# A change to a kernel

A Trainium2 kernel in Tile for eight cores. Each change is traced through the code before it is run; then its result is given, and at the end why.

## The inputs

From the reference program:

~~~python
D_MODEL = 1024
BATCH = 1
SEQ = 2048
DEPTH = 1
CHUNK = 64
QBLOCK = 128
EPS = 1e-6
NEG_INF = -1e30
DA_HEADS = 4
DA_QK_DIM = 64
DA_V_DIM = 128
DA_WIDTH = DA_HEADS * DA_V_DIM
GDN_HEADS = 4
GDN_K_DIM = 128
GDN_V_DIM = 128
GDN_WIDTH = GDN_HEADS * GDN_V_DIM
CONV_K = 4
GDN_CONV_DIM = 2 * GDN_HEADS * GDN_K_DIM + GDN_HEADS * GDN_V_DIM
N_BRANCH = 2
N_GROUPS = 4
EXPERTS_PER_GROUP = 8
N_EXPERTS = N_GROUPS * EXPERTS_PER_GROUP
TOP_K = 2
D_EXPERT = 512
MOE_BLOCK = 128
IN_SPLITS = [DA_HEADS * 2 * DA_QK_DIM, DA_HEADS * 2 * DA_QK_DIM, DA_HEADS * DA_V_DIM,
             GDN_HEADS * GDN_K_DIM, GDN_HEADS * GDN_K_DIM, GDN_HEADS * GDN_V_DIM, GDN_HEADS * GDN_V_DIM,
             GDN_HEADS, GDN_HEADS, N_BRANCH * D_MODEL]
D_IN = sum(IN_SPLITS)
kernel_name = 'hybrid_diffattn_gdn_hmoe_adaln'
~~~

The reference program's inputs, by name, type and shape, before any split over the cores:

~~~text
x: bfloat16 [1, 2048, 1024]
c: bfloat16 [1, 1024]
w_ada: bfloat16 [1, 1024, 6144]
b_ada: bfloat16 [1, 6144]
norm1_gain: bfloat16 [1, 1024]
w_in: bfloat16 [1, 1024, 5640]
da_q_norm: bfloat16 [1, 64]
da_k_norm: bfloat16 [1, 64]
da_lambda_q1: bfloat16 [1, 64]
da_lambda_k1: bfloat16 [1, 64]
da_lambda_q2: bfloat16 [1, 64]
da_lambda_k2: bfloat16 [1, 64]
da_out_norm: bfloat16 [1, 128]
gdn_conv: bfloat16 [1, 4, 1536]
gdn_a_log: bfloat16 [1, 4]
gdn_dt_bias: bfloat16 [1, 4]
gdn_out_norm: bfloat16 [1, 128]
w_branch_a: bfloat16 [1, 512, 1024]
w_branch_b: bfloat16 [1, 512, 1024]
w_out: bfloat16 [1, 1024, 1024]
norm2_gain: bfloat16 [1, 1024]
w_group: bfloat16 [1, 1024, 4]
b_group: bfloat16 [1, 4]
w_router: bfloat16 [1, 1024, 32]
b_router: bfloat16 [1, 32]
w1: bfloat16 [1, 32, 1024, 512]
w3: bfloat16 [1, 32, 1024, 512]
w2: bfloat16 [1, 32, 512, 1024]
~~~

## The kernel

This version passes the check below. Parts that the changes do not touch are left out, as marked.

~~~python
import math
import numpy as np
import ml_dtypes
import concourse.bass as bass
from concourse import mybir
from concourse.kernels.custom_comms import mesh
F = mybir.dt.float32
H = mybir.dt.float16
FR = mybir.dt.float32r
B = mybir.dt.bfloat16
I32 = mybir.dt.int32
U32 = mybir.dt.uint32
ACT = mybir.ActivationFunctionType
OP = mybir.AluOpType
AX = mybir.AxisListType
G8 = [list(range(8))]
EPS = 1e-6
# ... lines 18 to 20 left out
def _consts():
# ... lines 22 to 33 left out
    jj, ii = i[:, None], i[None, :]
# ... lines 35 to 50 left out
        row = np.ones((8, 512), np.float32)
# ... lines 52 to 63 left out
def kernel(tc, ins, outs):
    nc = tc.nc
    dbg = {o.name: o for o in outs[1:]}
    V, S, T, P = nc.vector, nc.scalar, nc.tensor, nc.gpsimd
    pid = nc.partition_id()
# ... lines 69 to 78 left out
    with es:
        pc = es.enter_context(tc.sbuf_pool(name="pc", bufs=1))
        ps = es.enter_context(tc.psum_pool(name="ps", bufs=1))
        def psum(shape, dt=F, tag="mm", name="pst"):
            return ps.tile(shape, dt, tag=tag, bufs={"mm": 4, "tp": 2, "at": 2}[tag], name=name)
        rows = pc.tile([96, 128], B, name="rows")
# ... lines 85 to 94 left out
        for hh in range(2):
# ... lines 96 to 100 left out
        xo = pc.tile([128, 2, 1024], B, name="xo")
# ... lines 102 to 112 left out
        ident = cst[:, 0:128]
# ... lines 114 to 116 left out
        identh = pc.tile([128, 128], H, name="identh")
# ... lines 118 to 125 left out
        def rsq(dst, src, eps):
            V.tensor_scalar(dst, src, eps, None, OP.add)
            P.tensor_tensor(dst, dst, negh[0:dst.shape[0], :].to_broadcast(list(dst.shape)), OP.pow)
        cols = pc.tile([128, 96], F, name="cols")
        pcol = psum([128, 96], B, tag="tp")
        T.transpose(pcol[:, 0:22], rows[0:22, :], identb[0:22, 0:22])
        V.tensor_copy(cols[:, 0:22], pcol[:, 0:22])
        pcol = psum([128, 96], B, tag="tp")
        T.transpose(pcol[:], rows[:], identb[0:96, 0:96])
        V.tensor_copy(cols[:, 22:96], pcol[:, 22:96])
        conv_c = lambda t, j: cols[:, 30 + t * 12 + j:31 + t * 12 + j]
        V.tensor_scalar(cols[:, 78:79], cols[:, 78:79], 0.8, None, OP.mult)
        V.tensor_scalar(cols[64:128, 80:81], cols[64:128, 80:81], 8.0, None, OP.mult)
        modc = pc.tile([128, 48], F, name="modc")
        th = pm.tile([128, 8], F, name="th")
        S.activation(th[:], cols[:, 0:8], ACT.Tanh, scale=0.5)
        sc = pm.tile([128, 8], F, name="sc")
        V.scalar_tensor_tensor(sc[:], th[:], 1.0, cols[:, 0:8], OP.add, OP.mult)
        V.tensor_scalar(sc[:], sc[:], 0.5, None, OP.mult)
        s2 = pm.tile([128, 8, 2], B, name="s2")
        V.tensor_copy(s2[:, :, 0], sc[:])
        V.tensor_tensor(s2[:, :, 1], sc[:], s2[:, :, 0], OP.subtract)
        pmod = psum([128, 12], tag="tp")
# ... lines 149 to 156 left out
        V.tensor_tensor(m6[:], m6[:], cols[:, 8:14], OP.add)
        m8 = pm.tile([128, 8, 6], F, name="m8")
        mesh.tile_mesh_allgather_device(tc, m8[:], m6[:], "R P F -> S P R F", replica_groups=G8)
        V.tensor_copy(modc[:], m8[:].rearrange("p r j -> p (r j)"))
        A1 = pc.tile([128, 8], F, name="A1")
        V.scalar_tensor_tensor(A1[:], modc[:, 8:16], 1.0, cols[:, 14:22], OP.add, OP.mult)
        V.tensor_scalar(A1[:], A1[:], 32.0, None, OP.mult)
        A2 = pc.tile([128, 8], F, name="A2")
        es_r = ExitStack()
        recv = es_r.enter_context(tc.sbuf_pool(name="recv", bufs=1))
        RA = recv.tile([97, 8, 512], FR, name="RA")
# ... lines 168 to 174 stand in the diff
        hT = pw.tile([128, 8, 2, 132], H, name="hT")
        def xnorm(dst, src, n):
            junk = pm.tile([128, 1024], F, tag="junk", bufs=1, name="junk")
            ss = pm.tile([128, 1], F, tag="ss", bufs=3, name="ss")
            S.activation(junk[0:n, :], src, ACT.Square, accum_out=ss[0:n, :])
            rsq(ss[0:n, :], ss[0:n, :], 1024 * EPS)
            S.activation(dst, src, ACT.Copy, scale=ss[0:n, 0:1])
        xn = pm.tile([128, 2, 1024], F, name="xn")
        xhn = pm.tile([8, 1024], F, name="xhn")
        for t in range(2):
            xnorm(xn[:, t, :], xo[:, t, :], 128)
        xnorm(xhn[:], xh[:], 8)
        pth = psum([128, 8, 8], tag="at")
        for k in range(8):
            T.transpose(pth[:, k, :], xhn[:, k * 128:(k + 1) * 128], ident[0:8, 0:8])
        for k2 in range(4):
            pt = psum([128, 2, 2, 128], tag="mm")
            for dk in range(2):
                k = 2 * k2 + dk
                for t in range(2):
                    T.transpose(pt[:, dk, t, :], xn[:, t, k * 128:(k + 1) * 128], ident)
            for dk in range(2):
                k = 2 * k2 + dk
                if dk:
                    V.tensor_scalar(hT[:, k, :, 4:132], pt[:, dk, :, :], A1[:, k:k + 1], modc[:, k:k + 1], OP.mult, OP.add)
                else:
                    S.activation(hT[:, k, :, 4:132], pt[:, dk, :, :], ACT.Identity, scale=A1[:, k:k + 1], bias=modc[:, k:k + 1])
        for k in range(8):
            V.tensor_scalar(hT[:, k, :, 0:4], pth[:, k, :].rearrange("p (t c) -> p t c", t=2), A1[:, k:k + 1], modc[:, k:k + 1], OP.mult, OP.add)
        V.tensor_scalar(hT[:, :, 0, 0:4], hT[:, :, 0, 0:4], misc[:, 0:1], None, OP.mult)
        V.scalar_tensor_tensor(A2[:], modc[:, 32:40], 1.0, cols[:, 22:30], OP.add, OP.mult)
        V.tensor_scalar(A2[:], A2[:], 32.0, None, OP.mult)
        es_m.close()
        es_o = ExitStack()
        pC = es_o.enter_context(tc.sbuf_pool(name="pC", bufs=1, side="right"))
        recvC = pC.tile([128, 8, 384], H, name="recvC")
        wa = pC.tile([128, 4, 1024], B, name="wa")
        wbb = pC.tile([128, 4, 1024], B, name="wbb")
        wo = pC.tile([128, 8, 1024], B, name="wo")
# ... lines 214 to 220 stand in the diff
        def tokmm(wf, n, t):
            pq = psum([128, 512], tag="mm")
            for k in range(8):
                T.matmul(pq[:, 0:n], hT[:, k, t, 4:132], wf[:, k, 0:n], start=(k == 0), stop=(k == 7))
            return pq
        sendB = psnd.tile([128, 8, 512], H, tag="send", name="sendB")
        sendG = psnd.tile([128, 8, 2], F, name="sendG")
        for sec in range(3):
            wf = load_cols(1536 + sec * 512)
            if sec < 2:
                psc = psum([128, 4, 2, 2], tag="tp")
                si4 = pw.tile([128, 4, 256], F, tag="si4", bufs=2, name="si4")
            for hd in range(4):
                j = sec * 4 + hd
                pq = psum([128, 2, 132], tag="mm")
                for k in range(8):
                    T.matmul(pq[:], wf[:, k, hd * 128:(hd + 1) * 128], hT[:, k, :, :], start=(k == 0), stop=(k == 7))
                y = pw.tile([128, 2, 128], F, tag="y", bufs=2, name="y")
                S.activation(y[:], pq[:, :, 1:129], ACT.Copy, scale=conv_c(0, j))
                for tap in range(1, 4):
                    V.scalar_tensor_tensor(y[:], pq[:, :, 1 + tap:129 + tap], conv_c(tap, j), y[:], OP.mult, OP.add)
                tt = pw.tile([128, 256], F, tag="tt", bufs=2, name="tt")
                yf = y[:].rearrange("p t f -> p (t f)")
                S.activation(tt[:], yf, ACT.Tanh, scale=0.5)
                if sec < 2:
                    V.scalar_tensor_tensor(si4[:, hd, :], tt[:], 1.0, yf, OP.add, OP.mult)
                    sq = pw.tile([128, 256], FR, tag="sq", bufs=2, name="sq")
                    S.activation(sq[:], si4[:, hd, :], ACT.Square)
                    for t in range(2):
                        T.matmul(psc[:, hd, t, :], sq[:, t * 128:(t + 1) * 128], ones2r[:], start=True, stop=True)
                else:
                    sv = pw.tile([128, 256], H, tag="sv", bufs=2, name="sv")
                    V.scalar_tensor_tensor(sv[:], tt[:], 1.0, yf, OP.add, OP.mult)
                    pt = psum([128, 2, 128], H, tag="tp")
                    for t in range(2):
                        T.transpose(pt[:, t, :], sv[:, t * 128:t * 128 + 128], identh[:])
                    S.mul(sendB[:, 2 * hd:2 * hd + 2, 384:512], pt[:], 0.5)
            if sec < 2:
                rq = pw.tile([128, 8], F, tag="rq", bufs=2, name="rq")
# ... lines 260 to 262 left out
                for hd in range(4):
# ... lines 264 to 267 left out
                    dst = sendB[:, 2 * hd:2 * hd + 2, sec * 128:sec * 128 + 128]
                    V.scalar_tensor_tensor(dst, si4[:, hd, :].rearrange("p (t f) -> p t f", t=2), (128.0 ** -0.5) if sec == 0 else 1.0, pr_[:], OP.mult, OP.mult)
                    if sec == 1:
                        pt = psum([128, 2, 128], H, tag="tp")
# ... lines 272 to 274 left out
        wf = load_cols(3584, 8)
# ... lines 276 to 306 left out
        wf = load_cols(1024)
        for t in range(2):
            pq = tokmm(wf, 512, t)
            src = pq[:].rearrange("p (h d) -> p h d", d=128)
            dst = sv4[:, :, t, 0:128].rearrange("p (h m) d -> p h m d", m=2)
# ... lines 312 to 319 left out
        for g in range(2):
            raw4 = pw.tile([128, 4, 256], F, tag="si4", bufs=2, name="raw4")
            psc = psum([128, 4, 2, 2], tag="tp")
            for s in range(4):
# ... lines 324 to 328 left out
                sq = pw.tile([128, 256], FR, tag="sq", bufs=2, name="sq")
# ... lines 330 to 347 left out
        wf = load_cols(3072)
        for t in range(2):
            pq = tokmm(wf, 512, t)
            tt = pw.tile([128, 512], F, tag="tz", bufs=2, name="tz")
            S.activation(tt[:], pq[:], ACT.Tanh, scale=0.5)
            V.scalar_tensor_tensor(zt[:, t, :], tt[:], 1.0, pq[:], OP.add, OP.mult)
        P.tensor_scalar(zt[:], zt[:], 0.5, None, OP.mult)
        for c in range(4):
            wf = load_cols(3592 + c * 512)
            for t in range(2):
                pq = tokmm(wf, 512, t)
                tt = pw.tile([128, 512], F, tag="tz", bufs=2, name="tz")
                S.activation(tt[:], pq[:], ACT.Tanh, scale=0.5)
                V.tensor_scalar(gt[:, t, c * 512:(c + 1) * 512], tt[:], 0.5, 0.5, OP.mult, OP.add)
        es_w.close()
        for wt_, nm_, kk in ((wa, "w_branch_a", 4), (wbb, "w_branch_b", 4), (wo, "w_out", 8)):
            nc.sync.dma_start(wt_[:], ins[nm_][0].rearrange("(k p) f -> p k f", p=128))
        d_y = [nc.dram_tensor("d_y%d" % c, [2048, 512], B) for c in range(2)]
        d_yr = [nc.dram_tensor("d_yr%d" % c, [2048, 512], B) for c in range(2)]
        zr = pc.tile([128, 512], B, name="zr")
        V.memset(zr[:], 0.0)
        for c in range(2):
            for hh in range(2):
                nc.sync.dma_start(d_y[c][hh * 1024:(hh + 1) * 1024, :].rearrange("(c p) f -> p c f", p=128), zr[:].unsqueeze(1).to_broadcast([128, 8, 512]))
        nlam = pc.tile([128, 1], F, name="nlam")
        with tc.sbuf_pool(name="plam", bufs=1) as pl:
            lt = pl.tile([128, 4, 64], B, name="lt")
            for n, nm in enumerate(("da_lambda_q1", "da_lambda_k1", "da_lambda_q2", "da_lambda_k2")):
                nc.sync.dma_start(lt[:, n, :], ins[nm][0, :].partition_broadcast(128))
# ... lines 377 to 379 left out
            V.tensor_reduce(sm[:], pr[:], AX.X, OP.add)
            ex = pl.tile([128, 2], F, name="ex")
            S.activation(ex[:], sm[:], ACT.Exp)
            V.tensor_tensor(nlam[:], ex[:, 1:2], ex[:, 0:1], OP.subtract)
            V.tensor_scalar(nlam[:], nlam[:], -0.2, None, OP.add)
        if "d_RA" in dbg:
            nc.sync.dma_start(dbg["d_RA"][:, :, :], RA[0:64].bitcast(F))
            nc.sync.dma_start(dbg["d_RV"][:, :, :], RV[:])
            nc.sync.dma_start(dbg["d_RB"][:, :, :], RB[:])
            nc.sync.dma_start(dbg["d_RG"][:, :, :], RG[:])
# ... lines 390 to 395 stand in the diff
        tri, blk = cst[:, 128:256], cst[:, 256:384]
        hm = [cst[:, 640:641], cst[:, 641:642]]
        be, gg = RG[:, :, 0], RG[:, :, 1]
        gcl = pg.tile([128, 16], F, name="gcl")
        gc, gl = gcl[:, 0:8], gcl[:, 8:16]
        onesf = pg.tile([128, 128], F, name="onesf")
        V.memset(onesf[:], 1.0)
        gh = pg.tile([128, 2, 8], F, name="gh")
        for a in range(2):
            V.tensor_scalar(gh[:, a, :], gg, hm[a], None, OP.mult)
        ggc = pg.tile([128, 8], F, name="ggc")
        V.tensor_copy(ggc[:], gg)
        p1 = psum([128, 32], tag="tp")
# ... lines 409 to 411 left out
        egl = pg.tile([128, 2, 8], F, name="egl")
        V.tensor_copy(gcl[:], p1[:, 0:16])
        S.activation(egl[:].rearrange("p a t -> p (a t)"), p1[:, 16:32], ACT.Exp)
# ... lines 415 to 421 left out
        V.tensor_tensor(kdx[:], gl, gc, OP.subtract)
        S.activation(kdx[:], kdx[:], ACT.Exp)
        QD = pg.tile([128, 8, 128], FR, name="QD")
        KV = pg.tile([128, 8, 256], FR, name="KV")
        QK = pg.tile([128, 8, 128], FR, name="QK")
        kd = pg.tile([128, 8, 128], FR, name="kd")
        TT = pg.tile([128, 8, 128], FR, name="TT")
# ... lines 429 to 431 left out
        Tm = pg2.tile([128, 8, 128], FR, name="Tm")
        P.tensor_copy(Tm[:], ident.unsqueeze(1).to_broadcast([128, 8, 128]))
        P.tensor_copy(TT[:], ident.unsqueeze(1).to_broadcast([128, 8, 128]))
        bc = lambda col: col.to_broadcast([128, 128])
        for t in range(8):
            pgc = psum([128, 384], tag="mm")
            T.matmul(pgc[:, 0:128], bc(gcl[:, t:t + 1]), ident, start=True, stop=True)
            T.matmul(pgc[:, 128:256], bc(gcl[:, t:t + 1]), ident, start=True, stop=False)
            T.matmul(pgc[:, 128:256], identb, csb[:, 128:256], start=False, stop=True)
            T.matmul(pgc[:, 256:384], bc(RG[:, t, 0:1]), ident, start=True, stop=True)
# ... lines 442 to 445 left out
            pk = psum([128, 256], tag="mm")
            T.matmul(pk[:, 0:128], RB[:, t, 128:256], RB[:, t, 128:256], start=True, stop=True)
            T.matmul(pk[:, 128:256], RB[:, t, 128:256], RB[:, t, 0:128], start=True, stop=True)
            V.tensor_tensor(QK[:, t, :], pk[:, 128:256], DT[:], OP.mult)
            V.tensor_tensor(DT[:], DT[:], pgc[:, 256:384], OP.mult)
            V.tensor_tensor(LT[:, t, :], pk[:, 0:128], DT[:], OP.mult)
            P.tensor_tensor(QD[:, t, :], RB[:, t, 0:128], er[:], OP.mult)
            P.tensor_scalar(kd[:, t, :], RB[:, t, 256:384], kdx[:, t:t + 1], None, OP.mult)
            P.tensor_scalar(KV[:, t, 0:128], RB[:, t, 256:384], bex[:, t:t + 1], None, OP.mult)
            P.tensor_scalar(KV[:, t, 128:256], RB[:, t, 384:512], RG[:, t, 0:1], None, OP.mult)
        for n in range(6):
            for q4 in range(2):
                sl4 = slice(q4 * 4, q4 * 4 + 4)
                LM = pg2.tile([128, 4, 128], FR, tag="LM", bufs=2, name="LM")
                P.tensor_tensor(LM[:], LT[:, sl4, :], csb[:, 256 + n * 128:384 + n * 128].unsqueeze(1).to_broadcast([128, 4, 128]), OP.mult)
                px_ = psum([128, 4, 128], tag="mm")
                for a in range(4):
                    T.matmul(px_[:, a, :], LM[:, a, :], Tm[:, q4 * 4 + a, :], start=True, stop=True)
                X = pg2.tile([128, 4, 128], FR, tag="X", bufs=2, name="X")
                S.copy(X[:], px_[:])
                py = psum([128, 4, 128], tag="mm")
                for a in range(4):
                    T.matmul(py[:, a, :], X[:, a, :], TT[:, q4 * 4 + a, :], start=True, stop=True)
                if n < 5:
                    pz = psum([128, 4, 128], tag="mm")
                    for a in range(4):
                        T.matmul(pz[:, a, :], TT[:, q4 * 4 + a, :], X[:, a, :], start=True, stop=True)
                    V.tensor_tensor(Tm[:, sl4, :], Tm[:, sl4, :].bitcast(F), pz[:], OP.subtract)
                V.tensor_tensor(TT[:, sl4, :], TT[:, sl4, :].bitcast(F), py[:], OP.subtract)
# ... lines 475 to 497 stand in the diff
            V.tensor_tensor(QD[:, t, :], QD[:, t, :].bitcast(F), pA[:, 2, :], OP.subtract)
        V.memset(St[:, 0, 0:128].bitcast(F), 0.0)
        V.tensor_copy(St[:, 0, 128:256], identb)
# ... lines 501 to 507 stand in the diff
        for t in range(8):
            pG = psum([128, 128], tag="mm")
            for a in range(2):
                T.matmul(pG[:, a * 64:a * 64 + 64], St[:, 2 * t + a, 128:256], QD[:, t, a * 64:a * 64 + 64], start=True, stop=True)
            S.copy(G[:, t, :], pG[:])
            po = psum([128, 2, 128], tag="mm")
            T.matmul(po[:], QK[:, t, :], uu[:, t, :].unsqueeze(1).to_broadcast([128, 2, 128]), start=True, stop=False)
            T.matmul(po[:], QD[:, t, :], St[:, 2 * t:2 * t + 2, 0:128], start=False, stop=True)
            S.copy(sendC[0:64, t, 256:384], po[0:64, 0, :])
            S.copy(sendC[64:128, t, 256:384], po[64:128, 1, :])
        Sin = pg3.tile([128, 128], FR, name="Sin")
        V.tensor_scalar(Sin[:], SE[:, bass.ds((pid // 2) * 2, 1), :].rearrange("p o f -> p (o f)"), misc[:, 5:6], None, OP.mult)
        for t in range(8):
# ... lines 521 to 526 stand in the diff
            am = pt_.tile([128, 256], B, name="am")
            nc.sync.dma_start(am[:], d_cm[bass.ds(pid, 1), :, :].rearrange("o p f -> p (o f)"))
            mx = pt_.tile([128, 16, 4], F, name="mx")
            nm = pt_.tile([128, 16], F, name="nm")
            V.memset(mx[:], -3e38)
            def grp(n, off, c, m):
                t, r0 = c // 2, (c % 2) * 4
                return RA[0:n, r0:r0 + m, off + t * 128:off + t * 128 + 128]
            for g in range(4):
                for i in range(4 * g, 4 * g + 4):
                    for c in range(g + 1):
                        m = 4 if c < g else i - 4 * g + 1
                        n = m * 128
                        pq = psum([128, 512], tag="at")
# ... lines 541 to 544 left out
                        V.tensor_reduce(mx[:, i, c:c + 1], pq[:, 0:n], AX.X, OP.max)
                    V.tensor_reduce(nm[:, i:i + 1], mx[:, i, :], AX.X, OP.max, negate=True)
                ptr = psum([4, 128], tag="at")
                T.transpose(ptr[:], nm[:, 4 * g:4 * g + 4], ident)
                nr = pt_.tile([4, 128], FR, tag="nr", bufs=2, name="nr")
# ... lines 550 to 552 left out
                for kt in range(4 * g + 4):
                    d = max(0, kt - 4 * g)
                    pq = psum([128, 512], tag="at")
# ... lines 556 to 559 left out
                    e = pt_.tile([128, 512], H, tag="PT%d" % (kt % 16), bufs=1, name="PT")
                    S.activation(e[:, d * 128:512], pq[:, d * 128:512], ACT.Exp)
                    PT.append(e)
                for rr_ in range(4):
                    i = 4 * g + rr_
                    po = psum([128, 130], tag="at")
# ... lines 566 to 575 left out
        if "d_C" in dbg:
            nc.sync.dma_start(dbg["d_C"][:, :, :], recvC[:])
        if "stop2" in dbg:
            return
        rall = pc.tile([128, 8, 8], F, name="rall")
# ... lines 581 to 587 stand in the diff
        d_oall = [nc.dram_tensor("d_oall%d" % c, [2048, 512], B) for c in range(2)]
        pwm = es.enter_context(tc.sbuf_pool(name="pwm", bufs=1))
        gate_ = pwm.tile([128, 2], H, name="gate_")
        nc.sync.dma_start(gate_[:, 0:2], recvC[:, 7, 382:384])
        w1 = pwm.tile([128, 32, 512], B, name="w1")
        w3 = pwm.tile([128, 32, 512], B, name="w3")
        for j in range(4):
# ... lines 595 to 693 stand in the diff
                S.activation(sm[:, 4:8], lg[:, 32:36], ACT.Exp, bias=sm[:, 1:2], accum_out=sm[:, 2:3])
                V.reciprocal(sm[:, 3:4], sm[:, 2:3])
                V.tensor_scalar(sm[:, 8:12], lg[:, 32:36], sm[:, 0:1], None, OP.is_equal)
                V.tensor_scalar(sm[:, 8:12], sm[:, 8:12], 1e30, -1e30, OP.mult, OP.add)
                V.tensor_tensor(lg[:, 0:32].rearrange("p (g e) -> p g e", e=8), lg[:, 0:32].rearrange("p (g e) -> p g e", e=8), sm[:, 8:12].unsqueeze(2).to_broadcast([128, 4, 8]), OP.add)
                v8 = po_.tile([128, 8], F, tag="v8", bufs=2, name="v8")
                i8 = po_.tile([128, 8], U32, tag="i8", bufs=2, name="i8")
                V.max(v8[:], lg[:, 0:32])
                V.max_index(i8[:], v8[:], lg[:, 0:32])
                V.tensor_copy(pay[:, t, 0:2], i8[:, 0:2])
                V.tensor_tensor(sm[:, 4:5], v8[:, 1:2], v8[:, 0:1], OP.subtract)
# ... lines 705 to 709 left out
                e7 = po_.tile([128, 2], U32, tag="e7", bufs=2, name="e7")
# ... lines 711 to 713 left out
            pidx = po_.tile([128, 1], F, name="pidx")
            V.tensor_copy(pidx[:], csb[:, 1168:1169])
            V.tensor_scalar(gxf[:], gxf[:], pidx[:, 0:1], None, OP.add)
            V.tensor_copy(gidx[:], gxf[:])
            mesh.tile_mesh_allgather_device(tc, rall[:], pay[:].rearrange("p t f -> p (t f)"), "R P F -> S P R F", replica_groups=G8)
        es_o.close()
        if "d_x1" in dbg:
            nc.sync.dma_start(dbg["d_x1"][:, :, :], x1[:])
# ... lines 722 to 734 stand in the diff
            wt = pe.tile([128, 16], F, name="wt")
            V.memset(wt[:], 0.0)
            for j in range(4):
                ev = misc[:, 1 + j:2 + j]
                V.tensor_scalar(M4[:, j, :], rl[:, :, 0], ev, None, OP.is_equal)
                V.tensor_scalar(tmpm[:], rl[:, :, 1], ev, None, OP.is_equal)
                for msk, wcol in ((M4[:, j, :], 2), (tmpm[:], 3)):
                    tw = pe.tile([128, 16], F, tag="tw", bufs=2, name="tw")
                    V.tensor_tensor(tw[:], msk, rl[:, :, wcol], OP.mult)
# ... lines 744 to 747 left out
            pp = psum([128, 128], tag="mm")
# ... lines 749 to 762 left out
            V.tensor_tensor(cmpt[:], inc[:, :, 15:16].to_broadcast([128, 4, 16]), thr[:].unsqueeze(1).to_broadcast([128, 4, 16]), OP.is_gt)
            V.tensor_reduce(nblk[:], cmpt[:], AX.X, OP.add)
# ... lines 765 to 769 left out
            V.tensor_tensor(bst[:], bend[:], nblk[:], OP.subtract)
# ... lines 771 to 786 left out
            bei = pe.tile([128, 24], I32, name="bei")
# ... lines 788 to 812 left out
            fx = pe.tile([128, 4, 20], F, name="fx")
            V.scalar_tensor_tensor(fx[:, 0, :], sl[:, :, 1], 128.0, sl[:, :, 2], OP.mult, OP.add)
            V.scalar_tensor_tensor(fx[:, 1, :], sl[:, :, 0], 128.0, sl[:, :, 2], OP.mult, OP.add)
            V.tensor_scalar(fx[:, 3, :], sl[:, :, 5], -4096.0, 4096.0, OP.mult, OP.add)
            V.tensor_tensor(fx[:, 1, :], fx[:, 1, :], fx[:, 3, :], OP.add)
            V.tensor_tensor(fx[:, 2, :], sl[:, :, 3], sl[:, :, 4], OP.add)
            ix = pe.tile([128, 2, 20], U32, name="ix")
            V.tensor_copy(ix[:], fx[:, 0:2, :])
            def gather(gcol, tag="xg", bufs=NB):
                xg = pe.tile([128, 1024], B, tag=tag, bufs=bufs, name="xg")
                P.indirect_dma_start(out=xg[:], out_offset=None, in_=d_hall[:, :], in_offset=bass.IndirectOffsetOnAxis(ap=gcol, axis=0))
                return xg
            def up(xg, ev):
                xT = pe.tile([128, 8, 128], B, tag="xT", bufs=2, name="xT")
                pt = psum([128, 8, 128], B, tag="tp")
                for k in range(8):
                    T.transpose(pt[:, k, :], xg[:, k * 128:(k + 1) * 128], identb)
                for k in range(8):
                    if k % 2:
                        V.tensor_scalar(xT[:, k, :], pt[:, k, :], A2[:, k:k + 1], modc[:, 24 + k:25 + k], OP.mult, OP.add)
                    else:
                        S.activation(xT[:, k, :], pt[:, k, :], ACT.Identity, scale=A2[:, k:k + 1], bias=modc[:, 24 + k:25 + k])
                p1 = psum([128, 512], tag="mm")
                p3 = psum([128, 512], tag="mm")
                for k in range(8):
                    T.matmul(p1[:], xT[:, k, :], w1[:, bass.ds(ev * 8 + k, 1), :].rearrange("p o f -> p (o f)"), start=(k == 0), stop=(k == 7))
                for k in range(8):
                    T.matmul(p3[:], xT[:, k, :], w3[:, bass.ds(ev * 8 + k, 1), :].rearrange("p o f -> p (o f)"), start=(k == 0), stop=(k == 7))
                th = pe.tile([128, 512], F, tag="th", bufs=2, name="th")
                S.activation(th[:], p1[:], ACT.Silu)
                hid = pe.tile([128, 512], B, tag="hid", bufs=2, name="hid")
                V.tensor_tensor(hid[:], th[:], p3[:], OP.mult)
                return hid
            def turn(hid, tag="hT2", bufs=NB):
                pt2 = psum([128, 4, 128], B, tag="tp")
                for k in range(4):
                    T.transpose(pt2[:, k, :], hid[:, k * 128:(k + 1) * 128], identb)
# ... lines 850 to 863 stand in the diff
                evs.append(load_ev(bei[0:1, b:b + 1]))
                hid = up(xgs[b], evs[b])
                if prev is not None:
# ... lines 867 to 885 stand in the diff
                    yb = pe.tile([128, 512], B, tag="yb", bufs=2, name="yb")
                    for n, yy in ((0, ya), (1, yb)):
                        P.indirect_dma_start(out=yy[:], out_offset=None, in_=d_yr[c][:, :], in_offset=bass.IndirectOffsetOnAxis(ap=gidx[:, 2 * t + n:2 * t + n + 1], axis=0))
                    ys = pe.tile([128, 512], F, tag="ys", bufs=2, name="ys")
                    cs = slice(c * 512, (c + 1) * 512)
                    V.tensor_tensor(ys[:], ya[:], yb[:], OP.add)
                    V.tensor_tensor(ys[:], ys[:], g2b[:, cs], OP.mult)
                    ob_ = pe.tile([128, 512], B, tag="ob_", bufs=2, name="ob_")
                    V.tensor_tensor(ob_[:], ys[:], x1[:, t, cs], OP.add)
# ... lines 895 to 898 left out
~~~

## The check

Each version is built for the chip and then run in the instruction-level simulator with its race detector on. The run must end, and the outputs must be finite and agree with the reference within bounds. A version can fail by a data race, a semaphore race, a deadlock, NaN or inf, wrong values, a read of memory that it has not written, or a refusal by the build. The simulator fills memory that was never written with NaN and refuses most reads of bytes that still belong to an earlier tile. Tile gives a tile its slot at its first write; tiles of one tag take their slots in the order in which the code first writes them, while other ready work may be reordered; a deadlock over slots is found when the kernel is built.

## Change 1, to the kernel above

~~~diff
--- before.py
+++ after.py
@@ -168,7 +168,7 @@
         RV = recv.tile([128, 8, 260], H, name="RV")
         RB = recv.tile([128, 8, 512], H, name="RB")
         RG = recv.tile([128, 8, 2], F, name="RG")
-        zt = pc.tile([128, 2, 512], F, name="zt")
+        zt = pc.tile([128, 2, 512], H, name="zt")
         gt = pc.tile([128, 2, 2048], H, name="gt")
         es_w = ExitStack()
         pw = es_w.enter_context(tc.sbuf_pool(name="pw", bufs=1))
@@ -214,7 +214,7 @@
         es_s = ExitStack()
         psnd = es_s.enter_context(tc.sbuf_pool(name="psnd", bufs=1, side="right"))
         def load_cols(c0, n=512):
-            wf = pw.tile([128, 8, 512], B, tag="wf", bufs=6, name="wf")
+            wf = pw.tile([128, 8, 512], B, tag="wf", bufs=5, name="wf")
             for hh in range(2):
                 nc.sync.dma_start(wf[:, hh * 4:hh * 4 + 4, 0:n], w_in[hh * 512:(hh + 1) * 512, c0:c0 + n].rearrange("(k p) f -> p k f", p=128))
             return wf
@@ -390,6 +390,30 @@
             nc.sync.dma_start(dbg["d_z"][:, :, :], zt[:])
         if "stop1" in dbg:
             return
+        g2b = pc.tile([128, 1024], F, name="g2b")
+        g1b = pC.tile([128, 1024], F, name="g1b")
+        wr = pC.tile([128, 8, 36], B, name="wr")
+        nc.sync.dma_start(wr[:, :, 0:32], ins["w_router"][0].rearrange("(k p) f -> p k f", p=128))
+        nc.sync.dma_start(wr[:, :, 32:36], ins["w_group"][0].rearrange("(k p) f -> p k f", p=128))
+        rb = pC.tile([128, 36], B, name="rb")
+        nc.sync.dma_start(rb[:, 0:32], ins["b_router"][0, :].partition_broadcast(128))
+        nc.sync.dma_start(rb[:, 32:36], ins["b_group"][0, :].partition_broadcast(128))
+        wrf = pC.tile([128, 8, 36], F, name="wrf")
+        rbf = pC.tile([128, 36], F, name="rbf")
+        def prepare():
+            for dst, c0 in ((g1b, 16), (g2b, 40)):
+                for hh in range(2):
+                    pb = psum([128, 512], tag="tp")
+                    for k in range(4):
+                        T.matmul(pb[:, k * 128:(k + 1) * 128], modc[:, c0 + hh * 4 + k:c0 + hh * 4 + k + 1].to_broadcast([128, 128]), ident, start=True, stop=True)
+                    S.copy(dst[:, hh * 512:(hh + 1) * 512], pb[:])
+            P.tensor_copy(wrf[:], wr[:])
+            pb = psum([128, 36], tag="tp")
+            for k in range(8):
+                T.matmul(pb[:], modc[:, 24 + k:25 + k].to_broadcast([128, 128]), wrf[:, k, :], start=(k == 0), stop=(k == 7))
+            V.tensor_tensor(rbf[:], pb[:], rb[:], OP.add)
+            for k in range(8):
+                P.tensor_scalar(wrf[:, k, :], wrf[:, k, :], A2[:, k:k + 1], None, OP.mult)
         sendC = psnd.tile([128, 8, 384], H, tag="send", name="sendC")
         es_g = ExitStack()
         pg = es_g.enter_context(tc.sbuf_pool(name="pg", bufs=1, side="right"))
@@ -475,23 +499,18 @@
         es_g2.close()
         pg3 = es_g2.enter_context(tc.sbuf_pool(name="pg3", bufs=1, side="right"))
         uu = pg3.tile([128, 8, 128], FR, name="uu")
-        uh = pg3.tile([128, 8, 2, 128], FR, name="uh")
         AT = pg3.tile([128, 16, 128], FR, name="AT")
         G = pg3.tile([128, 8, 128], FR, name="G")
         St = pg3.tile([128, 17, 256], FR, name="St")
         for t in range(8):
             pu = psum([128, 256], tag="mm")
             T.matmul(pu[:], TT[:, t, :], KV[:, t, :], start=True, stop=True)
-            w2 = pg3.tile([128, 2, 128], FR, tag="w2", bufs=2, name="w2")
             wf_ = pg3.tile([128, 128], FR, tag="wf_", bufs=2, name="wf_")
             S.copy(wf_[:], pu[:, 0:128])
             S.copy(uu[:, t, :], pu[:, 128:256])
-            for a in range(2):
-                V.tensor_scalar(w2[:, a, :], pu[:, 0:128], hm[a], None, OP.mult)
-                V.tensor_scalar(uh[:, t, a, :], pu[:, 128:256], hm[a], None, OP.mult)
             pA = psum([128, 3, 128], tag="mm")
             for a in range(2):
-                T.matmul(pA[:, a, :], w2[:, a, :], kd[:, t, :], start=True, stop=True)
+                T.matmul(pA[:, a, :], wf_[a * 64:a * 64 + 64, :], kd[a * 64:a * 64 + 64, t, :], start=True, stop=True)
             T.matmul(pA[:, 2, :], wf_[:], QK[:, t, :], start=True, stop=True)
             for a in range(2):
                 V.scalar_tensor_tensor(AT[:, 2 * t + a, :], ident, egl[:, a, t:t + 1], pA[:, a, :], OP.mult, OP.subtract)
@@ -501,7 +520,7 @@
         for c in range(16):
             pS = psum([128, 256], tag="tp")
             T.matmul(pS[:], AT[:, c, :], St[:, c, :], start=True, stop=False)
-            T.matmul(pS[:, 0:128], kd[:, c // 2, :], uh[:, c // 2, c % 2, :], start=False, stop=True)
+            T.matmul(pS[:, 0:128], kd[c % 2 * 64:c % 2 * 64 + 64, c // 2, :], uu[c % 2 * 64:c % 2 * 64 + 64, c // 2, :], start=False, stop=True)
             V.tensor_copy(St[:, c + 1, :], pS[:])
         SE = pg3.tile([128, 8, 128], F, name="SE")
         mesh.tile_mesh_allgather_device(tc, SE[:], St[:, 16, 0:128].bitcast(F), "R P F -> S P R F", replica_groups=G8)
@@ -521,6 +540,7 @@
             pf_ = psum([128, 128], tag="tp")
             T.matmul(pf_[:], G[:, t, :], Sin[:], start=True, stop=True)
             V.tensor_tensor(sendC[:, t, 256:384], sendC[:, t, 256:384], pf_[:], OP.add)
+        prepare()
         qs = lambda n, i: RA[0:n, i % 8, (i // 8) * 128:(i // 8) * 128 + 128]
         ks = lambda n, i: RA[0:n, i % 8, 256 + (i // 8) * 128:384 + (i // 8) * 128]
         with tc.sbuf_pool(name="pat", bufs=1) as pt_:
@@ -581,7 +601,6 @@
         gidx = pc.tile([128, 4], U32, name="gidx")
         px1 = es.enter_context(tc.sbuf_pool(name="px1", bufs=1))
         x1 = px1.tile([128, 2, 1024], F, name="x1")
-        g2b = px1.tile([128, 1024], F, name="g2b")
         d_h = [nc.dram_tensor("d_h%d" % t, [128, 1024], B) for t in range(2)]
         d_hall = nc.dram_tensor("d_hall", [2048, 1024], B)
         d_o = [nc.dram_tensor("d_o%d" % c, [256, 512], B) for c in range(2)]
@@ -595,99 +614,85 @@
             nc.sync.dma_start(w1[:, j * 8:(j + 1) * 8, :], ins["w1"][0, bass.ds(pid + 8 * j, 1), :, :].rearrange("o (k p) f -> p (o k) f", p=128))
             nc.sync.dma_start(w3[:, j * 8:(j + 1) * 8, :], ins["w3"][0, bass.ds(pid + 8 * j, 1), :, :].rearrange("o (k p) f -> p (o k) f", p=128))
         with tc.sbuf_pool(name="po", bufs=1, side="right") as po_:
-            g1b = po_.tile([128, 1024], F, name="g1b")
-            for dst, c0 in ((g1b, 16), (g2b, 40)):
-                for hh in range(2):
-                    pb = psum([128, 512], tag="mm")
-                    for k in range(4):
-                        T.matmul(pb[:, k * 128:(k + 1) * 128], modc[:, c0 + hh * 4 + k:c0 + hh * 4 + k + 1].to_broadcast([128, 128]), ident, start=True, stop=True)
-                    V.tensor_copy(dst[:, hh * 512:(hh + 1) * 512], pb[:])
-            wr = po_.tile([128, 8, 36], B, name="wr")
-            nc.scalar.dma_start(wr[:, :, 0:32], ins["w_router"][0].rearrange("(k p) f -> p k f", p=128))
-            nc.scalar.dma_start(wr[:, :, 32:36], ins["w_group"][0].rearrange("(k p) f -> p k f", p=128))
-            wrf = po_.tile([128, 8, 36], F, name="wrf")
-            V.tensor_copy(wrf[:], wr[:])
-            rb = po_.tile([128, 36], B, name="rb")
-            nc.scalar.dma_start(rb[:, 0:32], ins["b_router"][0, :].partition_broadcast(128))
-            nc.scalar.dma_start(rb[:, 32:36], ins["b_group"][0, :].partition_broadcast(128))
             oaT = po_.tile([128, 4, 256], H, name="oaT")
             obT = po_.tile([128, 4, 256], H, name="obT")
             rv = recvC[:].rearrange("p (h m) f -> p h m f", m=2)
             for t in range(2):
                 oa = po_.tile([128, 4, 128], F, tag="oa", bufs=2, name="oa")
                 V.scalar_tensor_tensor(oa[:], rv[:, :, 1, t * 128:t * 128 + 128], nlam[:, 0:1], rv[:, :, 0, t * 128:t * 128 + 128], OP.mult, OP.add)
-                ob = po_.tile([128, 4, 128], F, tag="ob", bufs=2, name="ob")
-                V.tensor_copy(ob[:], rv[:, :, t, 256:384])
+                ob = rv[:, :, t, 256:384]
                 ss = po_.tile([128, 8], F, tag="ss8", bufs=2, name="ss8")
-                sq = po_.tile([128, 8, 128], F, tag="sq8", bufs=1, name="sq8")
-                V.tensor_scalar(sq[:, 0:4, :], oa[:], 1.84e19, -1.84e19, OP.min, OP.max)
-                V.scalar_tensor_tensor(sq[:, 0:4, :], sq[:, 0:4, :], 1.0 / 128, sq[:, 0:4, :], OP.mult, OP.mult)
-                V.scalar_tensor_tensor(sq[:, 4:8, :], ob[:], 1.0 / 128, ob[:], OP.mult, OP.mult)
-                V.tensor_reduce(ss[:], sq[:], AX.X, OP.add)
+                sq = po_.tile([128, 4, 128], F, tag="sq8", bufs=2, name="sq8")
+                jk = po_.tile([128, 128], F, tag="jk", bufs=2, name="jk")
+                V.tensor_scalar(sq[:], oa[:], 1.84e19, -1.84e19, OP.min, OP.max)
+                for h in range(4):
+                    S.activation(jk[:], ob[:, h, :], ACT.Square, scale=128.0 ** -0.5, accum_out=ss[:, 4 + h:5 + h])
+                for h in range(4):
+                    S.activation(jk[:], sq[:, h, :], ACT.Square, scale=128.0 ** -0.5, accum_out=ss[:, h:h + 1])
                 fin = po_.tile([128, 8], F, tag="fin", bufs=2, name="fin")
                 V.tensor_scalar(fin[:], ss[:], 2.645e36, None, OP.is_lt)
                 rsq(ss[:], ss[:], EPS)
                 V.tensor_tensor(ss[:], ss[:], fin[:], OP.mult)
-                V.tensor_tensor(oa[:], oa[:], ss[:, 0:4].unsqueeze(2).to_broadcast([128, 4, 128]), OP.mult)
-                V.tensor_tensor(ob[:], ob[:], ss[:, 4:8].unsqueeze(2).to_broadcast([128, 4, 128]), OP.mult)
-                V.tensor_tensor(ob[:], ob[:], zt[:, t, :].rearrange("p (h d) -> p h d", d=128), OP.mult)
-                for src, dst, gcol in ((oa, oaT, 78), (ob, obT, 79)):
-                    pt = psum([128, 4, 128], tag="tp")
+                oah = po_.tile([128, 4, 128], H, tag="oah", bufs=2, name="oah")
+                obh = po_.tile([128, 4, 128], H, tag="obh", bufs=2, name="obh")
+                zv = zt[:, t, :].rearrange("p (h d) -> p h d", d=128)
+                for h in range(4):
+                    V.scalar_tensor_tensor(obh[:, h, :], ob[:, h, :], ss[:, 4 + h:5 + h], zv[:, h, :], OP.mult, OP.mult)
+                    V.tensor_scalar(oah[:, h, :], oa[:, h, :], ss[:, h:h + 1], None, OP.mult)
+                for src, dst, gcol in ((oah, oaT, 78), (obh, obT, 79)):
+                    pt = psum([128, 4, 128], H, tag="tp")
                     for h in range(4):
-                        T.transpose(pt[:, h, :], src[:, h, :], ident)
-                    V.tensor_scalar(dst[:, :, t * 128:(t + 1) * 128], pt[:], cols[:, gcol:gcol + 1], None, OP.mult)
+                        T.transpose(pt[:, h, :], src[:, h, :], identh[:])
+                    S.activation(dst[:, :, t * 128:(t + 1) * 128], pt[:], ACT.Copy, scale=cols[:, gcol:gcol + 1])
             mT = po_.tile([128, 8, 256], H, name="mT")
-            for t in range(2):
-                mg = po_.tile([128, 1024], H, tag="mg", bufs=2, name="mg")
-                for c in range(2):
-                    pa_ = psum([128, 512], tag="mm")
-                    pb = psum([128, 512], tag="mm")
-                    for k in range(4):
-                        T.matmul(pa_[:], oaT[:, k, t * 128:(t + 1) * 128], wa[:, k, c * 512:(c + 1) * 512], start=(k == 0), stop=(k == 3))
-                    for k in range(4):
-                        T.matmul(pb[:], obT[:, k, t * 128:(t + 1) * 128], wbb[:, k, c * 512:(c + 1) * 512], start=(k == 0), stop=(k == 3))
-                    tmp = po_.tile([128, 512], F, tag="tmp", bufs=2, name="tmp")
-                    V.tensor_tensor(mg[:, c * 512:(c + 1) * 512], gt[:, t, c * 512:(c + 1) * 512], pa_[:], OP.mult)
-                    V.tensor_tensor(tmp[:], gt[:, t, 1024 + c * 512:1536 + c * 512], pb[:], OP.mult)
-                    V.tensor_tensor(mg[:, c * 512:(c + 1) * 512], mg[:, c * 512:(c + 1) * 512], tmp[:], OP.add)
-                for hh in range(2):
-                    pt = psum([128, 4, 128], H, tag="tp")
-                    for k in range(4):
-                        T.transpose(pt[:, k, :], mg[:, (hh * 4 + k) * 128:(hh * 4 + k + 1) * 128], identh[:])
-                    S.copy(mT[:, hh * 4:hh * 4 + 4, t * 128:(t + 1) * 128], pt[:])
-            h2T = po_.tile([128, 8, 256], F, name="h2T")
+            x1r = po_.tile([128, 2, 8, 128], F, name="x1r")
             xb = po_.tile([128, 2, 1024], B, name="xb")
             pay = po_.tile([128, 2, 4], F, name="pay")
             gxf = po_.tile([128, 4], F, name="gxf")
             for t in range(2):
+                ma = po_.tile([128, 2, 1024], H, tag="ma", bufs=2, name="ma")
                 for c in range(2):
+                    cs = slice(c * 512, (c + 1) * 512)
+                    pa_ = psum([128, 512], tag="mm")
+                    pb = psum([128, 512], tag="mm")
+                    for k in range(4):
+                        T.matmul(pa_[:], oaT[:, k, t * 128:(t + 1) * 128], wa[:, k, cs], start=(k == 0), stop=(k == 3))
+                    for k in range(4):
+                        T.matmul(pb[:], obT[:, k, t * 128:(t + 1) * 128], wbb[:, k, cs], start=(k == 0), stop=(k == 3))
+                    V.tensor_tensor(ma[:, 0, cs], gt[:, t, cs], pa_[:], OP.mult)
+                    V.tensor_tensor(ma[:, 1, cs], gt[:, t, 1024 + c * 512:1536 + c * 512], pb[:], OP.mult)
+                for hh in range(2):
+                    pt = psum([128, 4, 128], tag="tp")
+                    for k in range(4):
+                        ks_ = slice((hh * 4 + k) * 128, (hh * 4 + k + 1) * 128)
+                        for n in range(2):
+                            T.matmul(pt[:, k, :], ma[:, n, ks_], identh[:], start=(n == 0), stop=(n == 1))
+                    S.copy(mT[:, hh * 4:hh * 4 + 4, t * 128:(t + 1) * 128], pt[:])
+                for c in range(2):
+                    cs = slice(c * 512, (c + 1) * 512)
                     pm_ = psum([128, 512], tag="mm")
                     for k in range(8):
-                        T.matmul(pm_[:], mT[:, k, t * 128:(t + 1) * 128], wo[:, k, c * 512:(c + 1) * 512], start=(k == 0), stop=(k == 7))
-                    cs = slice(c * 512, (c + 1) * 512)
-                    V.tensor_tensor(x1[:, t, cs], pm_[:], g1b[:, cs], OP.mult)
-                    V.tensor_tensor(x1[:, t, cs], x1[:, t, cs], xo[:, t, cs], OP.add)
+                        T.matmul(pm_[:], mT[:, k, t * 128:(t + 1) * 128], wo[:, k, cs], start=(k == 0), stop=(k == 7))
+                    tg = po_.tile([128, 512], F, tag="tg", bufs=2, name="tg")
+                    V.tensor_tensor(tg[:], pm_[:], g1b[:, cs], OP.mult)
+                    P.tensor_tensor(x1[:, t, cs], tg[:], xo[:, t, cs], OP.add)
                 junk = po_.tile([128, 1024], B, tag="junk2", bufs=2, name="junk2")
-                ss = po_.tile([128, 1], F, tag="ssx", bufs=2, name="ssx")
-                S.activation(junk[:], x1[:, t, :], ACT.Square, accum_out=ss[:])
-                rsq(ss[:], ss[:], 1024 * EPS)
-                xn2 = po_.tile([128, 1024], F, tag="xn2", bufs=1, name="xn2")
-                S.activation(xn2[:], x1[:, t, :], ACT.Copy, scale=ss[:, 0:1])
-                V.tensor_copy(xb[:, t, :], xn2[:])
+                ssx = po_.tile([128, 1], F, tag="ssx", bufs=2, name="ssx")
+                S.activation(junk[:], x1[:, t, :], ACT.Square, accum_out=ssx[:])
+                rsq(ssx[:], ssx[:], 1024 * EPS)
+                S.activation(xb[:, t, :], x1[:, t, :], ACT.Copy, scale=ssx[:, 0:1])
                 nc.sync.dma_start(d_h[t][:, :], xb[:, t, :])
                 mesh.tile_mesh_allgather_device(tc, d_hall[t * 1024:(t + 1) * 1024, :], d_h[t][:, :], replica_groups=G8)
                 for hh in range(2):
-                    pt = psum([128, 4, 128], tag="tp")
+                    pt = psum([128, 4, 128], tag="at")
                     for k in range(4):
-                        T.transpose(pt[:, k, :], xn2[:, (hh * 4 + k) * 128:(hh * 4 + k + 1) * 128], ident)
-                    for k in range(4):
-                        kk = hh * 4 + k
-                        V.tensor_scalar(h2T[:, kk, t * 128:(t + 1) * 128], pt[:, k, :], A2[:, kk:kk + 1], modc[:, 24 + kk:25 + kk], OP.mult, OP.add)
-                pl_ = psum([128, 36], tag="mm")
+                        T.transpose(pt[:, k, :], x1[:, t, (hh * 4 + k) * 128:(hh * 4 + k + 1) * 128], ident)
+                    V.tensor_copy(x1r[:, t, hh * 4:hh * 4 + 4, :], pt[:])
+                pl_ = psum([128, 36], tag="tp")
                 for k in range(8):
-                    T.matmul(pl_[:], h2T[:, k, t * 128:(t + 1) * 128], wrf[:, k, :], start=(k == 0), stop=(k == 7))
+                    T.matmul(pl_[:], x1r[:, t, k, :], wrf[:, k, :], start=(k == 0), stop=(k == 7))
                 lg = po_.tile([128, 36], F, tag="lg", bufs=2, name="lg")
-                V.tensor_tensor(lg[:], pl_[:], rb[:], OP.add)
+                V.scalar_tensor_tensor(lg[:], pl_[:], ssx[:, 0:1], rbf[:], OP.mult, OP.add)
                 sm = po_.tile([128, 12], F, tag="rsm", bufs=2, name="rsm")
                 V.tensor_reduce(sm[:, 0:1], lg[:, 32:36], AX.X, OP.max)
                 V.tensor_scalar(sm[:, 1:2], sm[:, 0:1], -1.0, None, OP.mult)
@@ -722,13 +727,9 @@
             nc.sync.dma_start(dbg["d_rall"][:, :, :], rall[:])
         if "stop3" in dbg:
             return
-        NB = 8
+        NB = 7
         with tc.sbuf_pool(name="pe", bufs=1, side="right") as pe:
             w2 = pe.tile([128, 16, 1024], B, name="w2")
-            gate2 = pe.tile([1, 2], B, name="gate2")
-            nc.sync.dma_start(gate2[:], d_hall[2047:2048, 1022:1024])
-            for j in range(4):
-                nc.sync.dma_start(w2[:, j * 4:(j + 1) * 4, :], ins["w2"][0, bass.ds(pid + 8 * j, 1), :, :].rearrange("o (k p) f -> p (o k) f", p=128))
             rl = rall[:].rearrange("p r (t f) -> p (r t) f", f=4)
             M4 = pe.tile([128, 4, 16], F, name="M4")
             tmpm = pe.tile([128, 16], F, name="tmpm")
@@ -850,14 +851,37 @@
                 hT2 = pe.tile([128, 4, 128], B, tag=tag, bufs=bufs, name="hT2")
                 V.tensor_copy(hT2[:], pt2[:])
                 return hT2
-            def down(hT2, ev, c, wcol, scol):
+            def down(hT2, wts, ev, c, wcol, scol):
                 py = psum([128, 512], tag="at")
                 for k in range(4):
-                    T.matmul(py[:], hT2[:, k, :], w2[:, bass.ds(ev * 4 + k, 1), c * 512:(c + 1) * 512].rearrange("p o f -> p (o f)"), start=(k == 0), stop=(k == 3))
+                    T.matmul(py[:], hT2[:, k, :], (wts[:, k, c * 512:(c + 1) * 512] if isinstance(ev, int) else wts[:, bass.ds(ev * 4 + k, 1), c * 512:(c + 1) * 512].rearrange("p o f -> p (o f)")), start=(k == 0), stop=(k == 3))
                 yo = pe.tile([128, 512], B, tag="yo", bufs=6, name="yo")
                 S.activation(yo[:], py[:], ACT.Copy, scale=wcol)
-                P.indirect_dma_start(out=d_y[c][:, :], out_offset=bass.IndirectOffsetOnAxis(ap=scol, axis=0), in_=yo[:], in_offset=None, bounds_check=2047, oob_is_err=False)
+                ii = P.indirect_dma_start(out=d_y[c][:, :], out_offset=bass.IndirectOffsetOnAxis(ap=scol, axis=0), in_=yo[:], in_offset=None, bounds_check=2047, oob_is_err=False)
+                ii = ii.ins
+                if not isinstance(ev, int):
+                    tc.declare_no_dep(ii, group="sc%d" % c, reason="distinct rows") if scs[c] else None
+                    tc.add_to_no_dep_group("sc%d" % c, ii)
+                    scs[c] = True
+            scs = [False, False]
             load_ev = lambda col: nc.values_load(col, engines=[mybir.EngineType.PE], min_val=0, max_val=3, skip_runtime_bounds_check_because="clamped to 0..3 above")
+            nx = nc.values_load(bei[0:1, 20:21], min_val=0, max_val=19 - NB, skip_runtime_bounds_check_because="at most 19 blocks hold 2048 slots of 4 experts")
+            with tc.For_i(0, nx, 1) as iv:
+                ev = load_ev(bei[0:1, bass.ds(iv + NB, 1)])
+                ixd = pe.tile([128, 2], U32, tag="ixd", bufs=2, name="ixd")
+                V.tensor_copy(ixd[:].unsqueeze(2), ix[:, :, bass.ds(iv + NB, 1)])
+                fxd = pe.tile([128, 1], F, tag="fxd", bufs=2, name="fxd")
+                V.tensor_copy(fxd[:], fx[:, 2, bass.ds(iv + NB, 1)])
+                w2d = pe.tile([128, 4, 1024], B, tag="w2d", bufs=1, name="w2d")
+                evd = nc.values_load(bei[0:1, bass.ds(iv + NB, 1)], engines=[mybir.EngineType.SP], min_val=0, max_val=3, skip_runtime_bounds_check_because="clamped to 0..3 above")
+                nc.sync.dma_start(w2d[:], ins["w2"][0, bass.ds(pid + evd * 8, 1), :, :].rearrange("o (k p) f -> p (o k) f", p=128))
+                hTd = turn(up(gather(ixd[:, 0:1], "xgd", 1), ev), "hT2d", 1)
+                for c in range(2):
+                    down(hTd, w2d, 0, c, fxd[:, 0:1], ixd[:, 1:2])
+            gate2 = pe.tile([1, 2], B, name="gate2")
+            nc.sync.dma_start(gate2[:], d_hall[2047:2048, 1022:1024])
+            for j in range(4):
+                nc.sync.dma_start(w2[:, j * 4:(j + 1) * 4, :], ins["w2"][0, bass.ds(pid + 8 * j, 1), :, :].rearrange("o (k p) f -> p (o k) f", p=128))
             xgs = [gather(ix[:, 0, b:b + 1]) for b in range(NB)]
             evs, hTs, prev = [], [], None
             for b in range(NB):
@@ -867,19 +891,9 @@
                     hTs.append(turn(prev))
                 prev = hid
             hTs.append(turn(prev))
-            nx = nc.values_load(bei[0:1, 20:21], min_val=0, max_val=19 - NB, skip_runtime_bounds_check_because="at most 19 blocks hold 2048 slots of 4 experts")
-            with tc.For_i(0, nx, 1) as iv:
-                ev = load_ev(bei[0:1, bass.ds(iv + NB, 1)])
-                ixd = pe.tile([128, 2], U32, tag="ixd", bufs=2, name="ixd")
-                V.tensor_copy(ixd[:].unsqueeze(2), ix[:, :, bass.ds(iv + NB, 1)])
-                fxd = pe.tile([128, 1], F, tag="fxd", bufs=2, name="fxd")
-                V.tensor_copy(fxd[:], fx[:, 2, bass.ds(iv + NB, 1)])
-                hTd = turn(up(gather(ixd[:, 0:1], "xgd", 1), ev), "hT2d", 1)
-                for c in range(2):
-                    down(hTd, ev, c, fxd[:, 0:1], ixd[:, 1:2])
             for c in range(2):
                 for b in range(NB):
-                    down(hTs[b], evs[b], c, fx[:, 2, b:b + 1], ix[:, 1, b:b + 1])
+                    down(hTs[b], w2, evs[b], c, fx[:, 2, b:b + 1], ix[:, 1, b:b + 1])
                 mesh.tile_mesh_alltoall_device(tc, d_yr[c][:, :].rearrange("(s p j) f -> p s (j f)", s=8, p=128), d_y[c][:, :].rearrange("(s p j) f -> p s (j f)", s=8, p=128), "R P S F -> S P R F", replica_groups=G8)
                 for t in range(2):
                     ya = pe.tile([128, 512], B, tag="ya", bufs=2, name="ya")
~~~

### Trace

1. Hunks in order.
- `zt` goes from F to H.
- `wf` goes from bufs=6 to 5.
- New tiles: `g2b` in `pc`; `g1b`, `wr`, `rb`, `wrf`, `rbf` in `pC`; and `prepare()` with PSUM tag "tp".
- GDN: `uh` and `w2` (masked copies) go. `pA[:, a, :]` and `pS` now take 64-partition operands.
- `prepare()` is called before attention.
- `po`: norms by ScalarE, fp16 transposes, the merge by two accumulating matmuls, the router on unnormalised `x1`.
- Experts: NB 8 to 7, the dynamic loop moved first with its own `w2d`, the `w2` load after it, scatters put in a no-dependency group.

2. `zt` as H. Its writers are `V.scalar_tensor_tensor(zt[:, t, :], ...)` and the in-place `P.tensor_scalar`, both SBUF outputs with conversion. The new reader is `zv[:, h, :]` as a tensor input. The debug DMA runs only under `dbg`. This is legal.

3. Space. Per partition, `zt` saves 2048 bytes and `wf` saves 8192. `pC` gains 4096 (`g1b`) + 576 (`wr`) + 72 (`rb`) + 1152 (`wrf`) + 144 (`rbf`) = 6040 before padding, and `pc` gains 4096 for `g2b`, which leaves `px1`. While `pw` is open the net is near zero. The full total cannot be formed from the printed lines.

4. `prepare()`. Does every input exist? `modc`, `A2`, `ident` are written long before; `wr` and `rb` are filled by the DMAs just above. `g1b` is `modc` column broadcast times identity: out[m,n] = modc[n], four disjoint 128-column slices of one 2 KiB bank, each a complete group. `rbf` needs the unscaled `wrf`; the matmuls precede the in-place `P.tensor_scalar(wrf...)` in code, and Tile tracks that write-after-read. Pool reads only SBUF here. Algebra: logits = ss·x1·(A2·W) + modc·W + b, which is what `lg` computes from `pl_`, `ssx` and `rbf`. The values agree.

5. GDN operands. `wf_[a * 64:a * 64 + 64, :]` against `kd[a * 64:a * 64 + 64, t, :]`: for a=0, K=64 on partitions 0 to 63; for a=1, K=64 on partitions 64 to 127. Start partitions match within each pair, both FR. The product equals the masked K=128 product, since the mask `hm[a]` selects a half. `wf_` is written by `S.copy` over all 128 partitions first. Arithmetic is right.

6. Can the two `pA` matmuls touch one bank together? `pA` is [128, 3, 128] F: 1536 bytes, one slot of tag "mm", one bank. a=0 writes columns 0 to 127, a=1 writes columns 128 to 255, both on all 128 output partitions, so the same four quadrants. Before the change both used K=128, so each occupied every row group and the array could not run them side by side. Now they occupy row groups {0,1} and {2,3}. The Trainium skill's tensor engine page says matmuls on distinct row groups run concurrently, about 4 ns apart, while its PSUM page says different row tiles cannot access one bank at the same time, that software must order them, and that such pairs raise `PSUM_COLLISION` at four or more fp32 columns; here there are 128.

7. Does a line separate them? The loop body is one `T.matmul(pA[:, a, :], ...)` per a, nothing between. Both belong to one engine, and their outputs are disjoint columns, so the only order is the queue's. Tile's bank tracking orders two different engines; between two TensorE instructions it leaves queue order, which is not enough across row tiles, and the safe form is one PSUM tile for each row tile. Here both share `pA`. Semaphore waits for `wf_` and `kd` are met before a=0, so a=1 needs no fresh wait. For t=0, t=3 and t=7 the pair is the same: eight unordered pairs.

8. The third `pA` matmul, `wf_[:]` with K=128, covers all row groups. It overlaps the row groups of both earlier ones, a milder case than the half pair.

9. `pS`: `AT[:, c, :]` at K=128, then a K=64 matmul on rows 0 to 63 (c=0), 64 to 127 (c=1), 64 to 127 (c=15), adding into columns 0 to 127. The first clears the bank's bits and sets 256 columns; the second adds. Successive c use alternate "tp" slots, and `St[:, c + 1, :]` chains them through VectorE. No two half tiles meet in one bank here.

10. `po`. `ob` is now a view of `recvC`, alive until `es_o.close()` after the block. `ss` columns 0 to 7 are all written by eight `accum_out`s. The squares stay bounded: (1.84e19)²/128 is about 2.645e36, and 128 of them reach about 3.386e38, under fp32's maximum. fp16 transposes write H PSUM with 512 elements, an even count. The merge `T.matmul(pt[:, k, :], ma[:, n, ks_], identh[:], ...)` finishes each k's group before the next starts, so cleared bits do no harm. `P.tensor_tensor(x1...)` takes `tg` from SBUF, so no Pool operand lies in PSUM.

11. Expert loop. `bei[0:1, bass.ds(iv + NB, 1)]` reaches index 7 + 11 = 18, inside 24. `w2d` loads expert pid + 8·evd, the order in which `w1` and `w2` are packed by j. `w2` is written after the loop and read only by the static `down` calls. In the loop `ev` passed to `down` is 0, an int, so the group code is skipped.

12. Scatter group. The first static scatter per c joins without `declare_no_dep`, later ones drop mutual order. Is overlap harmful? Valid slots have distinct rows, and padded slots get +4096, past `bounds_check=2047`, so they write nothing. The all-to-all reads `d_y[c]` and still depends on every scatter. How the detector treats declared pairs is not shown; no fault is drawn from this.

13. Weighing. Values, sources and bounds hold in the printed lines. The one fault traced is step 6: two K=64 matmuls on different row groups, adjacent in the queue, into the same bank and quadrants of `pA`, with nothing that orders their completion. It occurs at t=0 and recurs for all t, ahead of the output. The forecast is a PSUM bank conflict; the residual doubt is whether the check models row tiles' concurrency.

Verdict before the run: it fails with a data race (chance of passing: 35 in 100).

### Result

The version failed with a data race.

~~~text
concourse.bass_interp.WorkerRaceCondition: Worker process crashed during simulation: 1 (exit code 1), 2 (exit code 1), 3 (exit code 1), 4 (exit code 1), 5 (exit code 1), 6 (exit code 1), 7 (exit code 1), 8 (exit code 1)
Worker 1 raised bass_rust.PsumBankConflict: PSUM bank conflict (core 0): PE WRITE(pst_1548) and the earlier PE WRITE(pst_1548) both use PSUM bank 4, partitions 0-31, and nothing orders them: the earlier instruction is PE instruction #1038 and engine PE is only synchronized with PE instructions through #1037. PSUM collision: two Tensor Engine matmuls from different row tiles (stationary operands at SBUF partitions 0 and 64, tiling mode 64x128) write the same PSUM bank quadrant (partitions 0-127 and 0-127) without ordering. The PE array runs different row tiles of one tiling mode concurrently; o [cut]
Prior Instruction I-1549 :  PE Matmult wait:S[Activation_88]>=113 out=[dt.float32@pst_1548_set:[[384, 128], [1, 128]]] in=[dt.float32r@kd_1134_set:[[1024, 64], [1, 128]], dt.float32r@wf__1545_set:[[128, 64], [1, 128]]] start_tensor_calc=True stop_tensor_calc=True tile_size=(64, 128) tile_position=(0, 0)  layer=timed_kernel
Current Instruction I-1550 :  PE Matmult out=[dt.float32@pst_1548_set+128:[[384, 128], [1, 128]]] in=[dt.float32r@kd_1134_set+65536:[[1024, 64], [1, 128]], dt.float32r@wf__1545_set+8192:[[128, 64], [1, 128]]] start_tensor_calc=True stop_tensor_calc=True tile_size=(64, 128) tile_position=(64, 0)  layer=timed_kernel
Prior Instruction Traceback:
File "kernel.py", line 513, in kernel
T.matmul(pA[:, a, :], wf_[a * 64:a * 64 + 64, :], kd[a * 64:a * 64 + 64, t, :], start=True, stop=True)
~~~

## Trying a fix

Steps 6 and 7 found this: I-1549 (a=0, tile_position (0, 0)) and I-1550 (a=1, (64, 0)) both write pst_1548 in bank 4, and PE is synchronized only through #1037, short of #1038. Each row tile needs its own PSUM tile; the K=128 product can stay with a=0.

~~~diff
--- before.py
+++ after.py
@@ -510,9 +510,11 @@
             S.copy(uu[:, t, :], pu[:, 128:256])
             pA = psum([128, 3, 128], tag="mm")
+            pB = psum([128, 128], tag="mm")
+            pH = (pA[:, 0, :], pB[:])
             for a in range(2):
-                T.matmul(pA[:, a, :], wf_[a * 64:a * 64 + 64, :], kd[a * 64:a * 64 + 64, t, :], start=True, stop=True)
+                T.matmul(pH[a], wf_[a * 64:a * 64 + 64, :], kd[a * 64:a * 64 + 64, t, :], start=True, stop=True)
             T.matmul(pA[:, 2, :], wf_[:], QK[:, t, :], start=True, stop=True)
             for a in range(2):
-                V.scalar_tensor_tensor(AT[:, 2 * t + a, :], ident, egl[:, a, t:t + 1], pA[:, a, :], OP.mult, OP.subtract)
+                V.scalar_tensor_tensor(AT[:, 2 * t + a, :], ident, egl[:, a, t:t + 1], pH[a], OP.mult, OP.subtract)
             V.tensor_tensor(QD[:, t, :], QD[:, t, :].bitcast(F), pA[:, 2, :], OP.subtract)
         V.memset(St[:, 0, 0:128].bitcast(F), 0.0)
~~~

Two live tiles never share a bank, so the halves no longer meet; reuse of a slot waits for its VectorE readers. Each t now takes three "mm" tiles, within the four slots, and the total stays at eight banks. The K=128 product and the K=64 one in `pS` differ in tiling mode, which the message does not blame. Later code, above all the scatter group, the moved expert loop and the router arithmetic, has not been reached and is the main risk. Chance of passing: 75 in 100.

The patched version passed the check.

The run confirms that the two half products no longer meet in one bank and that the later code, which the first failure kept from running, passes too; the patched version was not run on a chip. The patch cures the fault and keeps the whole change. It gives up one more "mm" slot for each t, three in place of two. The router and scatter hunks passed only together with the rest.

## Why change 1 failed

The deciding rule stands in the message and in the Trainium skill's PSUM page: different row tiles of one tiling mode run concurrently, may not write one bank quadrant together, and software must order them.

In the earlier kernel the masked `w2[:, a, :]` and `kd[:, t, :]` spanned all 128 partitions, so these two matmuls did not lie on different row tiles.

A chip would be harmed: the skill page reports error 1004 at four or more fp32 columns for such pairs; these have 128.

The trace in hindsight. The forecast was right, and steps 6 and 7 decided it.

Step 5's start partitions 0 and 64, and step 6's 1536 bytes and 128 columns, recount correctly. Step 12's padded rows (4096 and up, past 2047) and step 11's index 18 (7 + 11) also hold.

Step 8 remains a guess: it calls the full-K third matmul's overlap "a milder case". The patched version still writes `pA[:, 0, :]` at K=64 and `pA[:, 2, :]` at K=128 in one bank, and passed.

Step 3's total and step 12's declared scatters rested on unprinted behaviour; the patched version was built and accepted by the check, so neither fails there.

To carry over. When a masked full-K matmul is replaced by matmuls on partition halves, check whether halves on different row tiles write the same PSUM bank quadrant with nothing but queue order between them; disjoint columns do not separate them. The same holds for any two matmuls on different row tiles of one tiling mode.
